# Attention phase: the ScalarE waits that guard reuse of the transposed-probability slots, for the sample tile and the prompt tiles

A Trainium2 kernel in raw Bass, reviewed for correctness before it was run.

## The reference

~~~python
import jax, jax.numpy as jnp
from jax import lax
import numpy as np
D_MODEL = 1024
BATCH = 1
SEQ = 1024
DEPTH = 2
DEC_BATCH = 8
DEC_SEQ = 16
PAST_LEN = 512
CHUNK = 64
N_MIXERS = 2
N_A = (DEPTH + 1) // 2
N_B = DEPTH // 2
A_HEADS = 16
A_KV_HEADS = 4
A_HEAD_DIM = D_MODEL // A_HEADS
A_GROUP = A_HEADS // A_KV_HEADS
IDX_HEADS = 8
IDX_DIM = 64
TOPK_MAX = 256
Q_BLOCK = 128
A_SPLITS = [A_HEADS * A_HEAD_DIM, A_KV_HEADS * A_HEAD_DIM, A_KV_HEADS * A_HEAD_DIM,
            IDX_HEADS * IDX_DIM, IDX_DIM, IDX_HEADS]
A_IN = sum(A_SPLITS)
GLA_HEADS = 4
GLA_DK = D_MODEL // 2 // GLA_HEADS
GLA_DV = D_MODEL // GLA_HEADS
GLA_RANK = 16
GLA_TAU = 16.0
GLA_CHUNK = 64
B_SPLITS = [GLA_HEADS * GLA_DK, GLA_HEADS * GLA_DK, GLA_HEADS * GLA_DV, D_MODEL, GLA_RANK]
B_IN = sum(B_SPLITS)
D_FF = 4 * D_MODEL
EPS = 1e-6
kernel_name = 'dsa_gla_streaming_encoder_step'
def rmsnorm(x, g):
    xf = x.astype(jnp.float32)
    y = xf * lax.rsqrt(jnp.mean(xf * xf, axis=-1, keepdims=True) + EPS)
    return (y * g.astype(jnp.float32)).astype(x.dtype)
def split_cols(h, sizes):
    offs = np.cumsum(sizes)[:-1].tolist()
    return jnp.split(h, offs, axis=-1)
def sq_relu_mlp(x, w_up, w_down):
    return jnp.square(jax.nn.relu(x @ w_up)) @ w_down
def dsa_project(x, w_in):
    B, T, _ = x.shape
    q, k, v, qi, ki, wt = split_cols(x @ w_in, A_SPLITS)
    return (q.reshape(B, T, A_KV_HEADS, A_GROUP, A_HEAD_DIM),
            k.reshape(B, T, A_KV_HEADS, A_HEAD_DIM),
            v.reshape(B, T, A_KV_HEADS, A_HEAD_DIM),
            qi.reshape(B, T, IDX_HEADS, IDX_DIM), ki, wt)
def dsa_attend(q, qi, wt, q_pos, k, v, ki, topk):
    L = k.shape[1]
    s = jnp.einsum('bqhd,bld->bqhl', qi, ki).astype(jnp.float32) * (IDX_DIM ** -0.5)
    w = wt.astype(jnp.float32) * (IDX_HEADS ** -0.5)
    score = jnp.einsum('bqhl,bqh->bql', jax.nn.relu(s), w)
    limit = (q_pos // CHUNK + 1) * CHUNK
    adm = jnp.arange(L)[None, :] < limit[:, None]
    score = jnp.where(adm[None], score, -jnp.inf)
    _, idx = lax.top_k(score, topk)
    valid = idx < limit[None, :, None]
    k_sel = jax.vmap(lambda kk, ii: kk[ii])(k, idx)
    v_sel = jax.vmap(lambda vv, ii: vv[ii])(v, idx)
    logits = jnp.einsum('bqhgd,bqjhd->bqhgj', q, k_sel).astype(jnp.float32) * (A_HEAD_DIM ** -0.5)
    logits = jnp.where(valid[:, :, None, None, :], logits, -jnp.inf)
    p = jax.nn.softmax(logits, axis=-1).astype(v.dtype)
    o = jnp.einsum('bqhgj,bqjhd->bqhgd', p, v_sel)
    return o.reshape(o.shape[0], o.shape[1], A_HEADS * A_HEAD_DIM)
def dsa_prompt(x, w_in, w_o):
    B, S, _ = x.shape
    q, k, v, qi, ki, wt = dsa_project(x, w_in)
    topk = min(TOPK_MAX, S // 4)
    nb = S // Q_BLOCK
    def blocks(a):
        return jnp.moveaxis(a.reshape((B, nb, Q_BLOCK) + a.shape[2:]), 1, 0)
    pos = jnp.arange(S, dtype=jnp.int32).reshape(nb, Q_BLOCK)
    o = lax.map(lambda a: dsa_attend(a[0], a[1], a[2], a[3], k, v, ki, topk),
                (blocks(q), blocks(qi), blocks(wt), pos))
    o = jnp.moveaxis(o, 0, 1).reshape(B, S, A_HEADS * A_HEAD_DIM)
    return o @ w_o, k, v, ki
def dsa_sample(x, c_k, c_v, c_ki, w_in, w_o):
    B, T, _ = x.shape
    q, k, v, qi, ki, wt = dsa_project(x, w_in)
    past = c_k.shape[1]
    k_all = jnp.concatenate([c_k.astype(k.dtype), k], axis=1)
    v_all = jnp.concatenate([c_v.astype(v.dtype), v], axis=1)
    ki_all = jnp.concatenate([c_ki.astype(ki.dtype), ki], axis=1)
    topk = min(TOPK_MAX, (past + T) // 4)
    pos = past + jnp.arange(T, dtype=jnp.int32)
    o = dsa_attend(q, qi, wt, pos, k_all, v_all, ki_all, topk)
    return o @ w_o, k, v, ki
def gla_project(x, w_in, w_a2, b_a):
    B, T, _ = x.shape
    q, k, v, g, a = split_cols(x @ w_in, B_SPLITS)
    la = jax.nn.log_sigmoid((a @ w_a2 + b_a).astype(jnp.float32)) / GLA_TAU
    shp = (B, T, GLA_HEADS, GLA_DK)
    return (q.reshape(shp).astype(jnp.float32) * (GLA_DK ** -0.5),
            k.reshape(shp).astype(jnp.float32),
            v.reshape(B, T, GLA_HEADS, GLA_DV).astype(jnp.float32),
            la.reshape(shp), g)
def gla_chunk(S0, q, k, v, la):
    C = q.shape[1]
    b = jnp.cumsum(la, axis=1)
    causal = jnp.tril(jnp.ones((C, C), dtype=bool))
    diff = b[:, :, None] - b[:, None, :]
    decay = jnp.exp(jnp.where(causal[None, :, :, None, None], diff, -jnp.inf))
    A = jnp.einsum('bthk,bshk,btshk->bhts', q, k, decay)
    o = (jnp.einsum('bthk,bhkv->bthv', q * jnp.exp(b), S0)
         + jnp.einsum('bhts,bshv->bthv', A, v))
    bC = b[:, -1]
    S1 = (jnp.exp(bC)[..., None] * S0
          + jnp.einsum('bshk,bshv->bhkv', k * jnp.exp(bC[:, None] - b), v))
    return S1, o
def gla_output(o, g, norm_g, w_o):
    B, T = o.shape[0], o.shape[1]
    o = rmsnorm(o, norm_g).reshape(B, T, GLA_HEADS * GLA_DV)
    o = o * jax.nn.silu(g.astype(jnp.float32))
    return o.astype(g.dtype) @ w_o
def gla_prompt(x, w_in, w_a2, b_a, norm_g, w_o):
    B, S, _ = x.shape
    q, k, v, la, g = gla_project(x, w_in, w_a2, b_a)
    n = S // GLA_CHUNK
    def chunks(a):
        return jnp.moveaxis(a.reshape((B, n, GLA_CHUNK) + a.shape[2:]), 1, 0)
    S0 = jnp.zeros((B, GLA_HEADS, GLA_DK, GLA_DV), jnp.float32)
    S_fin, o = lax.scan(lambda s, xs: gla_chunk(s, xs[0], xs[1], xs[2], xs[3]), S0,
                        (chunks(q), chunks(k), chunks(v), chunks(la)))
    o = jnp.moveaxis(o, 0, 1).reshape(B, S, GLA_HEADS, GLA_DV)
    return gla_output(o, g, norm_g, w_o), S_fin.astype(x.dtype)
def gla_sample(x, state, w_in, w_a2, b_a, norm_g, w_o):
    q, k, v, la, g = gla_project(x, w_in, w_a2, b_a)
    S1, o = gla_chunk(state.astype(jnp.float32), q, k, v, la)
    return gla_output(o, g, norm_g, w_o), S1.astype(x.dtype)
def setup_inputs(seed: int = 0) -> dict:
    key = jax.random.key(seed)
    ks = jax.random.split(key, 20)
    f32 = jnp.float32
    nrm = lambda k, shp, s: jax.random.normal(k, shp, f32) * s
    return {
        'x_prompt': nrm(ks[0], (BATCH, SEQ, D_MODEL), 1.0),
        'x_sample': nrm(ks[1], (DEC_BATCH, DEC_SEQ, D_MODEL), 1.0),
        'cache_k': nrm(ks[2], (N_A, DEC_BATCH, PAST_LEN, A_KV_HEADS, A_HEAD_DIM), 1.0),
        'cache_v': nrm(ks[3], (N_A, DEC_BATCH, PAST_LEN, A_KV_HEADS, A_HEAD_DIM), 1.0),
        'cache_kidx': nrm(ks[4], (N_A, DEC_BATCH, PAST_LEN, IDX_DIM), 1.0),
        'state_gla': nrm(ks[5], (N_B, DEC_BATCH, GLA_HEADS, GLA_DK, GLA_DV), 1.0),
        'norm_mix': 1.0 + nrm(ks[6], (DEPTH, D_MODEL), 0.01),
        'norm_ffn': 1.0 + nrm(ks[7], (DEPTH, D_MODEL), 0.01),
        'norm_final': 1.0 + nrm(ks[8], (D_MODEL,), 0.01),
        'a_w_in': nrm(ks[9], (N_A, D_MODEL, A_IN), D_MODEL ** -0.5),
        'a_w_o': nrm(ks[10], (N_A, A_HEADS * A_HEAD_DIM, D_MODEL), (A_HEADS * A_HEAD_DIM) ** -0.5),
        'b_w_in': nrm(ks[11], (N_B, D_MODEL, B_IN), D_MODEL ** -0.5),
        'b_w_a2': nrm(ks[12], (N_B, GLA_RANK, GLA_HEADS * GLA_DK), GLA_RANK ** -0.5),
        'b_b_a': nrm(ks[13], (N_B, GLA_HEADS * GLA_DK), 0.1),
        'b_norm': 1.0 + nrm(ks[14], (N_B, GLA_DV), 0.01),
        'b_w_o': nrm(ks[15], (N_B, GLA_HEADS * GLA_DV, D_MODEL), (GLA_HEADS * GLA_DV) ** -0.5),
        'ffn_w_up': nrm(ks[16], (DEPTH, D_MODEL, D_FF), D_MODEL ** -0.5),
        'ffn_w_down': nrm(ks[17], (DEPTH, D_FF, D_MODEL), D_FF ** -0.5),
    }
def reference(x_prompt, x_sample, cache_k, cache_v, cache_kidx, state_gla,
              norm_mix, norm_ffn, norm_final, a_w_in, a_w_o,
              b_w_in, b_w_a2, b_b_a, b_norm, b_w_o, ffn_w_up, ffn_w_down):
    hp, hs = x_prompt, x_sample
    kp_l, vp_l, ip_l, sp_l = [], [], [], []
    ks_l, vs_l, is_l, ss_l = [], [], [], []
    for i in range(DEPTH):
        j = i // N_MIXERS
        up = rmsnorm(hp, norm_mix[i])
        us = rmsnorm(hs, norm_mix[i])
        if i % N_MIXERS == 0:
            mp, k1, v1, i1 = dsa_prompt(up, a_w_in[j], a_w_o[j])
            ms, k2, v2, i2 = dsa_sample(us, cache_k[j], cache_v[j], cache_kidx[j], a_w_in[j], a_w_o[j])
            kp_l.append(k1); vp_l.append(v1); ip_l.append(i1)
            ks_l.append(k2); vs_l.append(v2); is_l.append(i2)
        else:
            mp, s1 = gla_prompt(up, b_w_in[j], b_w_a2[j], b_b_a[j], b_norm[j], b_w_o[j])
            ms, s2 = gla_sample(us, state_gla[j], b_w_in[j], b_w_a2[j], b_b_a[j], b_norm[j], b_w_o[j])
            sp_l.append(s1); ss_l.append(s2)
        hp = hp + mp
        hs = hs + ms
        hp = hp + sq_relu_mlp(rmsnorm(hp, norm_ffn[i]), ffn_w_up[i], ffn_w_down[i])
        hs = hs + sq_relu_mlp(rmsnorm(hs, norm_ffn[i]), ffn_w_up[i], ffn_w_down[i])
    y_prompt = rmsnorm(hp, norm_final)
    y_sample = rmsnorm(hs, norm_final)
    k_prompt = jnp.stack(kp_l)
    v_prompt = jnp.stack(vp_l)
    kidx_prompt = jnp.stack(ip_l)
    gla_prompt_state = jnp.stack(sp_l)
    k_sample = jnp.stack(ks_l)
    v_sample = jnp.stack(vs_l)
    kidx_sample = jnp.stack(is_l)
    gla_sample_state = jnp.stack(ss_l)
    return (y_prompt, y_sample, k_prompt, v_prompt, kidx_prompt, gla_prompt_state,
            k_sample, v_sample, kidx_sample, gla_sample_state)
_drawn_inputs = setup_inputs
def setup_inputs(seed=0):
    import zlib
    import numpy as np
    out = dict(_drawn_inputs(seed))
    spreads = {}
    factors = {}
    for name, (base, spread) in spreads.items():
        noise = np.random.default_rng([zlib.crc32(name.encode()), seed]).standard_normal(out[name].shape)
        drawn = base * np.exp(spread * noise) if base else spread * noise
        out[name] = __import__('jax').numpy.asarray(drawn.astype(out[name].dtype))
    for name, factor in factors.items():
        out[name] = (out[name] * factor).astype(out[name].dtype)
    return out
~~~

## The kernel before

This version deadlocked:

~~~text
DeadlockException: Deadlock detected!
simulate(): machine quiescent with 17 timeline(s) still parked — deadlock:
  core 0 I-20954: parked on DeviceAcquire { device: Engine { engine: DVE, component: WAIT_STAGE }, role: OTHER, parts: DeviceParts { mask: 65535, mode: 0 } }
  core 0 I-3747: parked on SemWait { wait: SyncWait { sync_type: semaphore, id: 133, ant_name: Some("att_pv_done"), wait_mode: sem_ge_imm, wait_value: Some(2), wait_reg: None }, receive_overhead_ns: 0 }
  core 0 I-3841: parked on SemWait { wait: SyncWait { sync_type: semaphore, id: 131, ant_name: Some("att_turned"), wait_mode: sem_ge_imm, wait_value: Some(9), wait_reg: None }, receive_overhead_ns: 35 }
  core 0 I-3843: parked on DeviceAcquire { device: Engine { engine: Pool, component: WAIT_STAGE }, role: OTHER, parts: DeviceParts { mask: 65535, mode: 0 } }
  core 0 I-3845: parked on DeviceAcquire { device: Engine { engine: Pool, component: WAIT_STAGE }, role: OTHER, parts: DeviceParts { mask: 65535, mode: 0 } }
  core 0 I-3847: parked on DeviceAcquire { device: Engine { engine: Pool, component: WAIT_STAGE }, role: OTHER, parts: DeviceParts { mask: 65535, mode: 0 } }
  core 0 I-3849: parked on DeviceAcquire { device: Engine { engine: Pool, component: WAIT_STAGE }, role: OTHER, parts: DeviceParts { mask: 65535, mode: 0 } }
  core 0 I-3851: parked on DeviceAcquire { device: Engine { engine: Pool, component: WAIT_STAGE }, role: OTHER, parts: DeviceParts { mask: 65535, mode: 0 } }
[cut]
~~~

Parts that the change does not touch are left out, as marked.

~~~python
from contextlib import ExitStack
import numpy as np
import concourse.bass as bass
from concourse import mybir
F32 = mybir.dt.float32
F32R = mybir.dt.float32r
U32 = mybir.dt.uint32
BF16 = mybir.dt.bfloat16
F16 = mybir.dt.float16
ACT = mybir.ActivationFunctionType
ALU = mybir.AluOpType
AX = mybir.AxisListType
P = 128
D = 1024
KB = D // P
SEQ, DEC_B, DEC_T, PAST = 1024, 8, 16, 512
NT_P = SEQ // P
NT = NT_P + 1
TOK = NT * P
GRP = 3
NG = NT // GRP
GW = GRP * P
HEADS, KVH, HD = 16, 4, 64
IH, ID = 8, 64
TOPK_P, TOPK_S = 256, (PAST + DEC_T) // 4
CHUNK = 64
A_IN = HEADS * HD + 2 * KVH * HD + IH * ID + ID + IH
GH, DK, DV, RANK = 4, 128, 256, 16
TAU = 16.0
B_IN = 2 * GH * DK + GH * DV + D + RANK
FF = 4 * D
CW = 256
EPS = 1e-6
FILL = -3.0e38
MARK = -3.2e38
CUT = -3.1e38
NEG = -1.0e30
LEVELS = (64, 32, 16, 8, 4, 2, 1)
def bc(ap, n):
    return ap.rearrange("(a n) -> a n", a=1).broadcast_to([P, n])
class Block:
# ... lines 42 to 51 left out
    def sb(self, name, shape, dt=F32):
        return self.ctx.enter_context(self.nc.sbuf_tensor(f"{self.name}_{name}", shape, dt))
    def ps(self, name, shape, dt=F32):
        return self.ctx.enter_context(self.nc.psum_tensor(f"{self.name}_{name}", shape, dt))
    def sem(self, name):
        self.sems.append(self.nc.alloc_semaphore(f"{self.name}_{name}"))
        return self.sems[-1]
class Shared:
    def __init__(self, nc, ctx, name, ident, weights=True):
        def sb(what, shape, dt=F32):
            return ctx.enter_context(nc.sbuf_tensor(f"{name}_{what}", shape, dt))
# ... lines 63 to 70 left out
class TokenStage:
    XS = 4
# ... lines 73 to 116 left out
    def act_sumsq(self, e, t):
        if self.normed:
# ... lines 119 to 121 left out
            e.activation(self.junk[:, :], self.tile(t), ACT.Square, accum_out=self.ss[:, t:t + 1])\
# ... lines 123 to 140 left out
    def dve_norm(self, e, t):
        if self.normed:
# ... lines 143 to 151 left out
            e.scalar_tensor_tensor(self.u[:, t % 2, :], self.tile(t), self.rstd[:, t:t + 1], self.g[:, :],
# ... lines 153 to 160 left out
    def pe_transpose(self, e, t):
# ... lines 162 to 165 left out
        src = self.u[:, t % 2, :] if self.normed else self.tile(t)
# ... lines 167 to 182 left out
TERMS = ((0, 0), (0, 1), (1, 0))
class Gemm:
    NB = 4
    def __init__(self, b, sh, chunks, preset, slot0=0, h=None, residual=None, next_w=None, acc_ring=4):
# ... lines 187 to 206 left out
        for ci, c in enumerate(chunks):
            M = c["w"].shape[1]
# ... lines 209 to 261 left out
    def act_w_hi(self, act, ci):
        if ci > len(self.chunks) or (ci == len(self.chunks) and self.next_w is None):
            return
        M = self.width(ci)
# ... lines 266 to 269 left out
    def pool_w_lo(self, pool, ci):
        if ci > len(self.chunks) or (ci == len(self.chunks) and self.next_w is None):
            return
        M = self.width(ci)
# ... lines 274 to 358 left out
def gemm_phase(nc, name, sh, chunks, preset=False, slot0=0, src_dram=None, gamma=None, residual=None, h=None, next_w=None,
               next_gamma=None, spill=()):
    with Block(nc, name) as b:
# ... lines 362 to 370 left out
        NCH = len(chunks)
# ... lines 372 to 490 left out
def mlp_phase(nc, name, sh, h, w_up, w_down, next_gamma, next_w=None, y=None):
    NCH = FF // CW
    FB = CW // P
    UU = NG * FB
    DU = NT * (D // 512)
# ... lines 496 to 650 left out
CHOICE = list(range(T0, NT_P))[::-1]
NUMBER = {t: x for x, t in enumerate(CHOICE)}
ROUNDS = TOPK_P // 8
SEARCHED = (7, 6)
BITS = 32
BIG = 3.4e38
SCORE_AT = {t: sum((i + 1) * P for i in range(T0, t)) for t in range(T0, NT_P + 1)}
# ... lines 658 to 727 left out
class Found:
    PARTS = 5
# ... lines 730 to 740 left out
    def dve_part(self, dve, i, part):
        t = SEARCHED[i]
        L = (t + 1) * P
# ... lines 744 to 769 left out
def project_and_score_phase(nc, name, sh, chunks, slot0, qiT, wt, ki_out, score, cache_ki, ki_new, same_frame, s_bias, found):
    L_S, PB, CR = PAST + DEC_T, PAST // P, 3
    PAD = (-TOPK_S) % 8
    S_ROUNDS = (TOPK_S + PAD) // 8
    with Block(nc, name) as b:
# ... lines 775 to 780 left out
        RR = 3
# ... lines 782 to 800 left out
        FIRST = 6
# ... lines 802 to 810 left out
        PE_COST = {"s_new": 0.2, "s_turn": 0.5, "s_dots": 1.0}
# ... lines 812 to 889 left out
        with nc.Block() as block:
# ... lines 891 to 957 left out
            def _(pe):
# ... lines 959 to 972 left out
                for kind, t, ih in plan:
                    if kind == "unit":
                        gm.pe_unit(pe, t)
                    elif kind == "index":
# ... lines 977 to 979 left out
                        L = (t + 1) * P
# ... lines 981 to 1016 left out
            def _(act):
# ... lines 1018 to 1039 left out
                for kind, t, ih in plan:
# ... lines 1041 to 1052 left out
                    if kind == "index":
                        L = (t + 1) * P
# ... lines 1055 to 1126 left out
def attention_phase(nc, name, ident, qT, k_out, v_out, score, cache_k, cache_v, k_new, v_new, s_bias, rows_table, o, found, begun):
    SAMPLE = NT_P
    ORDER = [SAMPLE, 7, 6, 5, 4, 1, 3, 0, 2]
    PROMPT = [t for t in ORDER if t != SAMPLE]
    GH4 = HEADS // KVH
    PAIRS, PB, L_S = KVH // 2, PAST // P, PAST + DEC_T
    assert DEC_B * PAIRS == HEADS
    SR = 3
    N = NT * HEADS
    tile_at = lambda n: ORDER[n // HEADS]
    start_of = {t: HEADS * i for i, t in enumerate(ORDER)}
    prompt_no = {t: i for i, t in enumerate(PROMPT)}
    length = lambda n: L_S if tile_at(n) == SAMPLE else (tile_at(n) + 1) * P
    stream = lambda n: ((n - start_of[SAMPLE]) // PAIRS, n % PAIRS)
    assert start_of[SAMPLE] == 0
    NQ = (N - HEADS) // GH4
    quad_at = lambda q: HEADS + GH4 * q
    VALUES_AT = {quad_at(q) + 6 + 2 * half: (q, half) for q in range(NQ) for half in range(2)}
    OUT_AT, BACK_AT, FINISH_AT = ({quad_at(q) + later: q for q in range(NQ)} for later in (9, 10, 11))
    def quad(q):
        return q % (HEADS // GH4) // 2, q % 2
    def head(n):
        pair, y = quad((n - HEADS) // GH4)
        return (2 * pair + n % GH4 // 2) * GH4 + 2 * y + n % 2
    PREP = {n: r for r, n in enumerate((3, 5, 6, 8, 9, 11, 12, 14))}
# ... lines 1152 to 1163 left out
    prep_at = {i: r for r, i in prep_bank.items()}
    probs_slot = lambda n: 2 * SR + n % 2 if n < HEADS else n % (2 * SR + 2)
    def outs(g):
        first = start_of[SAMPLE] // GH4
        return g + max(0, min(g - first, HEADS // GH4))
    STORES = lambda t: PAIRS * 2 * GH4 if t == SAMPLE else 1
    def stored_before(i):
# ... lines 1171 to 1173 left out
    PARTS = {}
    for i, t in enumerate(SEARCHED):
        for part in range(Found.PARTS):
            PARTS[(1, 2, 4, 7, 10)[part] if i == 0 else HEADS + 2 * part] = (i, part)
    rounds_at = []
    for n in range(N):
# ... lines 1180 to 1183 left out
    with Block(nc, name) as b:
# ... lines 1185 to 1188 left out
        k_hi, k_lo = b.sb("k_hi", [P, KVH, SEQ], F32R), b.sb("k_lo", [P, KVH, SEQ], F32R)
        q_in, q_split = b.sb("q_in", [P, 2, HEADS, P]), b.sb("q_split", [P, 2, HEADS, P], F32R)
        q_s, q_new = b.sb("q_streams", [P, PAIRS, DEC_B, P]), b.sb("q_new", [P, PAIRS, GH4, P])
        PR = 2 * SR + 2
# ... lines 1193 to 1200 left out
        LR = 4
# ... lines 1202 to 1215 left out
        qk_done, masked, exp_done = b.sem("qk_done"), b.sem("masked"), b.sem("exp_done")
        turned, turned_out, pv_done = b.sem("turned"), b.sem("turned_out"), b.sem("pv_done")
        values_done, oT_out, turned_back = b.sem("values_done"), b.sem("oT_out"), b.sem("turned_back")
        rden_done, o_done = b.sem("rden_done"), b.sem("o_done")
        o_stored = [b.sem("o_stored0"), b.sem("o_stored1")]
        with nc.Block() as block:
            @block.sync
            def _(sp):
# ... lines 1224 to 1232 left out
                def load_stream(s):
# ... lines 1234 to 1237 left out
                    if s >= SR:
                        sp.wait_ge(pv_done, last + 1)
                    sp.dma_start(cv[:, s % SR, :, :], cache_v[s].rearrange("(k p) c -> p k c", p=P)).then_inc(cv_in[s % SR], 16)
                sp.dma_start(rows_raw[:, :, :], rows_table).then_inc(rows_in, 16)
# ... lines 1242 to 1260 left out
                for i, t in enumerate(ORDER):
                    if t != SAMPLE and prompt_no[t] + 2 < NT_P:
                        load_q(prompt_no[t] + 2)
                    sp.wait_ge(o_done, outs(KVH * (i + 1)))
                    if t != SAMPLE:
                        sp.dma_start(o[t * P:(t + 1) * P, :], ot[:, i % 2, :]).then_inc(o_stored[i % 2], 16)
                        continue
                    rows = o[SEQ:TOK, :].rearrange("(s t) (a c) -> a t s c", t=DEC_T, a=PAIRS)
                    for r in range(2):
                        for g in range(GH4):
                            p0, c0 = r * HD + g * DEC_T, (r * GH4 + g) * HD
                            tile = ot[p0:p0 + DEC_T, i % 2, :].rearrange("p (s a d) -> p s a d", a=PAIRS, d=HD)
                            for a in range(PAIRS):
                                sp.dma_start(rows[a][:, :, c0:c0 + HD], tile[:, :, a, :]).then_inc(o_stored[i % 2], 16)
                for i in range(2):
                    sp.wait_ge(o_stored[i], 16 * sum(STORES(ORDER[j]) for j in range(i, NT, 2)))
            @block.gpsimd
            def _(pool):
                pool.memset(q_s[:, :, :, :], 0.0).then_inc(qs_zero, 1)
                pool.memset(open_[:, :, :], 0.0).then_inc(opened, 1)
                pool.memset(none[:, :], 0.0).then_inc(opened, 1)
                pool.wait_ge(opened, 2)
                for t in range(T0):
                    pool.memset(open_[0:CHUNK, t, (t + 1) * P - CHUNK:(t + 1) * P], NEG).then_inc(opened, 1)
                pool.wait_ge(opened, 2 + T0)
                pool.wait_ge(k_loaded, 16)
                for r in range(NT_P):
                    if r >= 2:
                        pool.wait_ge(turned, prep_bank[r - 2] + 1)
                    pool.tensor_copy(twice[:, r % 2, :, :, :], kin[:, r, :, :].unsqueeze(2).broadcast_to([P, KVH, 2, HD]))\
                        .then_inc(k_doubled, 1)
                pool.wait_ge(k_doubled, NT_P)
                for x in range(NT_P):
                    pool.wait_ge(q_hi_done, x + 1)
                    pool.tensor_tensor(q_split[HD:P, x % 2, :, :], q_in[HD:P, x % 2, :, :],
                                       q_split[HD:P, x % 2, :, :].bitcast(F32), ALU.subtract).then_inc(q_lo_done, 1)
            @block.tensor
            def _(pe):
                def bank_free(i):
                    if i >= 2:
                        pe.wait_ge(turned_out, i - 1)
                        if i - 2 in prep_at:
                            pe.wait_ge(k_lo_done, prep_at[i - 2] + 1)
                pe.wait_ge(new_in, 16)
                for pair in range(PAIRS):
                    mm = pe.transpose(psT[:, 0, pair * P:(pair + 1) * P], nk[:, pair * P:(pair + 1) * P], ident[:, :])
                mm.then_inc(turned, 1)
                def turn_prompt_keys(r):
                    i = prep_bank[r]
                    bank_free(i)
                    pe.wait_ge(k_doubled, r + 1)
                    for v in range(KVH):
                        mm = pe.transpose(psT[:, i % 2, v * P:(v + 1) * P], twice[:, r % 2, v, :, :].rearrange("p r d -> p (r d)"), ident[:, :])
                    mm.then_inc(turned, 1)
                def turn_keys(n):
                    (s, pair), i = stream(n), key_bank[n]
                    bank_free(i)
                    pe.wait_ge(ck_in[s % SR], 16 * (s // SR + 1))
                    for k in range(PB):
                        mm = pe.transpose(psT[:, i % 2, k * P:(k + 1) * P], ck[:, s % SR, k, pair * P:(pair + 1) * P],
                                          ident[:, :])
                    mm.then_inc(turned, 1)
                def logits(n):
                    t, L, hd = tile_at(n), length(n), n % HEADS
                    if n >= 2:
                        pe.wait_ge(masked, n - 1)
                    if t == SAMPLE:
                        s, pair = stream(n)
                        pe.wait_ge(turned_out, key_bank[n] + 1)
                        if n == 0:
                            pe.wait_ge(qs_done, 2 * PAIRS)
                            pe.wait_ge(rows_done, 1)
                        H = L // 2
                        for j in range(2):
                            pe.matmul(slot[:, n % 2, j, 0:H], rows_of[:, s, :], s_bias[:, j * H:(j + 1) * H], start=True, stop=False)
                        for j, c0, rhs in ((0, 0, ckT[:, n % 2, 0:H]), (1, 0, ckT[:, n % 2, H:PAST]),
                                           (1, PAST - H, nkT[:, pair, s * DEC_T:(s + 1) * DEC_T])):
                            mm = pe.matmul(slot[:, n % 2, j, c0:c0 + rhs.shape[1]], q_s[:, pair, s, :], rhs,
                                           start=False, stop=(j == 0 or c0 > 0))
                    else:
                        x, k, hd = prompt_no[t], 1 if L <= 512 else 2, head(n)
                        if n == start_of[t]:
                            pe.wait_ge(q_lo_done, x + 1)
                        if n == start_of[PROMPT[0]]:
                            pe.wait_ge(k_lo_done, NT_P)
                        for j in range(k):
                            cols = slice(j * L // k, (j + 1) * L // k)
                            for y, keys in enumerate((k_hi, k_lo)):
                                mm = pe.matmul(slot[:, n % 2, j, 0:L // k], q_split[:, x % 2, hd, :],
                                               keys[:, hd // GH4, cols], start=(y == 0), stop=(y == 1))
                    mm.then_inc(qk_done, 1)
                def turn(n):
                    pe.wait_ge(exp_done, n + 1)
                    for x, i in enumerate(bank_of[n]):
                        bank_free(i)
                        for j, c0 in enumerate(range(4 * x * P, min(4 * (x + 1) * P, length(n)), P)):
                            w = min(P, length(n) - c0)
                            mm = pe.transpose(psT[0:w, i % 2, j * P:(j + 1) * P], lg[:, n % LR, c0:c0 + w], ident[:, :])
                        mm.then_inc(turned, 1)
                def stream_values(n):
                    dst = pv[:, n // GH4 % 2, n % GH4 * P:(n % GH4 + 1) * P]
                    pe.wait_ge(turned_out, bank_of[n][-1] + 1)
                    if n >= 2 * GH4 and n % GH4 == 0:
                        pe.wait_ge(o_done, outs(n // GH4 - 1))
                    s, pair = stream(n)
                    pe.wait_ge(cv_in[s % SR], 16 * (s // SR + 1))
                    if n == 0:
                        pe.wait_ge(new_v_in, 16)
                    for k in range(PB):
                        pe.matmul(dst, probs_T[:, probs_slot(n), k * P:(k + 1) * P],
                                  cv[:, s % SR, k, pair * P:(pair + 1) * P], start=(k == 0), stop=False)
                    pe.matmul(dst, probs_T[0:DEC_T, probs_slot(n), PAST:PAST + P], nv[:, s, pair * P:(pair + 1) * P],
                              start=False, stop=True).then_inc(pv_done, 1)
                def values(q, half):
                    n0, (pair, _) = quad_at(q), quad(q)
                    J = tile_at(n0) + 1
                    if half == 0:
                        pe.wait_ge(turned_out, bank_of[n0 + GH4 - 1][-1] + 1)
                        if q < 2:
                            pe.wait_ge(o_done, outs(HEADS // GH4 + q - 1))
                        if q == 0:
                            pe.wait_ge(v_loaded, 16)
                    for j in range(J * half // 2, J * (half + 1) // 2):
                        for r in range(2):
                            v, s0 = 2 * pair + r, probs_slot(n0 + 2 * r)
                            mm = pe.matmul(pv[r * HD:(r + 1) * HD, q % 2, 0:2 * P], vin[:, j, v * HD:(v + 1) * HD],
                                           probs_T[:, s0:s0 + 2, j * P:(j + 1) * P], start=(j == 0), stop=(j == J - 1))
                    if half == 1:
                        mm.then_inc(values_done, 1)
                def turn_back(q):
                    pe.wait_ge(oT_out, q + 1)
                    if q >= 2:
                        pe.wait_ge(o_done, outs(HEADS // GH4 + q - 1))
                    for x in range(2):
                        mm = pe.transpose(pv[:, q % 2, (2 + x) * P:(3 + x) * P], oT[:, q % 2, x * P:(x + 1) * P], ident[:, :])
                    mm.then_inc(turned_back, 1)
                for n in range(-1, N + 8):
                    if n + 1 in key_bank:
                        turn_keys(n + 1)
                    if n in PREP:
                        turn_prompt_keys(PREP[n])
                    if 0 <= n < N:
                        logits(n)
                    if 2 <= n < N + 2:
                        turn(n - 2)
                    if 3 <= n < HEADS + 3:
                        stream_values(n - 3)
                    if n in VALUES_AT:
                        values(*VALUES_AT[n])
                    if n in BACK_AT:
                        turn_back(BACK_AT[n])
            @block.scalar
            def _(act):
                def q_hi(x):
                    act.wait_ge(q_loaded[x % 2], 32 * (x // 2 + 1))
                    if x >= 2:
                        act.wait_ge(qk_done, start_of[PROMPT[x - 2]] + HEADS)
                    act.activation(q_split[:, x % 2, :, :], q_in[:, x % 2, :, :], ACT.Copy).then_inc(q_hi_done, 1)
                act.wait_ge(rows_in, 16)
                act.activation(rows_of[:, :, :], rows_raw[:, :, :], ACT.Copy).then_inc(rows_done, 1)
                act.wait_ge(turned, 1)
                act.activation(nkT[:, :, :], psT[:, 0, 0:PAIRS * P].rearrange("p (a n) -> p a n", n=P), ACT.Copy)\
                    .then_inc(turned_out, 1)
                act.wait_ge(qs_in, 16 * KVH)
                act.wait_ge(qs_zero, 1)
                for r in range(2):
                    for pair in range(PAIRS):
                        half = slice(r * HD, (r + 1) * HD)
                        act.activation(q_s[half, pair, :, half].rearrange("p b (g t) -> p g b t", t=DEC_T),
                                       q_new[half, pair, :, :].rearrange("p g (b t) -> p g b t", t=DEC_T), ACT.Copy)\
                            .then_inc(qs_done, 1)
                def prompt_keys_hi(r):
                    i = prep_bank[r]
                    act.wait_ge(turned, i + 1)
                    act.activation(k_hi[:, :, r * P:(r + 1) * P], psT[:, i % 2, :].rearrange("p (v n) -> p v n", v=KVH),
                                   ACT.Copy).then_inc(turned_out, 1)
                def keys_out(n):
                    i = key_bank[n]
                    act.wait_ge(turned, i + 1)
                    if n >= 2:
                        act.wait_ge(qk_done, n - 1)
                    act.activation(ckT[:, n % 2, :], psT[:, i % 2, :], ACT.Copy).then_inc(turned_out, 1)
                def turn_out(n):
                    for x, i in enumerate(bank_of[n]):
                        act.wait_ge(turned, i + 1)
                        if 2 <= n < HEADS:
                            act.wait_ge(pv_done, n - 1)
                        elif n < HEADS + 2 * GH4:
                            act.wait_ge(pv_done, HEADS)
                        else:
                            act.wait_ge(values_done, (n - HEADS) // GH4 - 1)
                        c0, c1 = 4 * x * P, min(4 * (x + 1) * P, length(n))
                        rows = P if (c1 - c0) % P == 0 else c1 - c0
                        cols = max(c1 - c0, P)
                        act.activation(probs_T[0:rows, probs_slot(n), c0:c0 + cols], psT[0:rows, i % 2, 0:cols], ACT.Copy)\
                            .then_inc(turned_out, 1)
                def oT_copy(q):
                    act.wait_ge(values_done, q + 1)
                    if q >= 2:
                        act.wait_ge(turned_back, q - 1)
                    act.activation(oT[:, q % 2, :], pv[:, q % 2, 0:2 * P], ACT.Copy).then_inc(oT_out, 1)
                for n in range(-1, N + 6):
                    if n + 1 in key_bank:
                        keys_out(n + 1)
                    if n in PREP:
                        prompt_keys_hi(PREP[n])
                    if n == 9:
                        q_hi(0)
                    if n == 11:
                        q_hi(1)
                    if 2 <= n < N + 2:
                        turn_out(n - 2)
                    if n in OUT_AT:
                        oT_copy(OUT_AT[n])
                    if 0 <= n < N:
                        t, L = tile_at(n), length(n)
                        act.wait_ge(masked, n + 1)
                        if n >= 4 * GH4:
                            act.wait_ge(rden_done, n // GH4 - 3)
                        x = lg[:, n % LR, 0:L]
                        act.activation(x, x, ACT.Exp, bias=nm[:, n % 4:n % 4 + 1], scale=-1.0,
                                       accum_out=den[:, n // GH4 % 4, n % GH4:n % GH4 + 1]).then_inc(exp_done, 1)
                        if n % HEADS == HEADS - 1 and t != SAMPLE and prompt_no[t] + 2 < NT_P:
                            q_hi(prompt_no[t] + 2)
            @block.vector
            def _(dve):
                def prompt_keys_lo(r):
                    i, cols = prep_bank[r], slice(r * P, (r + 1) * P)
                    dve.wait_ge(turned_out, i + 1)
                    dve.tensor_tensor(k_lo[:, :, cols], psT[:, i % 2, :].rearrange("p (v n) -> p v n", v=KVH),
                                      k_hi[:, :, cols].bitcast(F32), ALU.subtract).then_inc(k_lo_done, 1)
                def finish(g):
                    i, x = g // KVH, g % KVH
                    dve.wait_ge(exp_done, GH4 * (g + 1))
                    dve.reciprocal(rden[:, g % 2, :], den[:, g % 4, :]).then_inc(rden_done, 1)
                    dve.wait_ge(rden_done, g + 1)
                    if x == 0 and stored_before(i):
                        dve.wait_ge(o_stored[i % 2], stored_before(i))
                    if ORDER[i] == SAMPLE:
                        dve.wait_ge(pv_done, GH4 * (g + 1))
                        dst = ot[:, i % 2, x * GH4 * HD:(x + 1) * GH4 * HD].rearrange("p (h d) -> p h d", d=HD)
                        by = rden[:, g % 2, :].unsqueeze(2).broadcast_to([P, GH4, HD])
                        for r in range(2):
                            half = slice(r * HD, (r + 1) * HD)
                            src = pv[half, g % 2, :].rearrange("p (h c) -> p h c", h=GH4)
                            dve.tensor_tensor(dst[half], src[:, :, half], by[half], ALU.mult).then_inc(o_done, 1)
                    else:
                        q = g - HEADS // GH4
                        dve.wait_ge(turned_back, q + 1)
                        pair, y = quad(q)
                        dst = ot[:, i % 2, :].rearrange("p (a r y x d) -> p a r y x d", a=PAIRS, r=2, y=2, x=2)[:, pair, :, y, :, :]
                        by = rden[:, g % 2, :].rearrange("p (r x) -> p r x", r=2).unsqueeze(3).broadcast_to([P, 2, 2, HD])
                        dve.tensor_tensor(dst, pv[:, q % 2, 2 * P:4 * P].rearrange("p (x r d) -> p r x d", x=2, r=2), by, ALU.mult)\
                            .then_inc(o_done, 1)
                for n in range(N + 8):
                    if n < N:
                        t, L = tile_at(n), length(n)
                        if n in PREP:
                            prompt_keys_lo(PREP[n])
                        dve.wait_ge(qk_done, n + 1)
                        if n == start_of[t] and (t < T0 or t == SAMPLE):
                            dve.wait_ge(opened, 2 + T0)
                        if n == start_of[t] and t in SEARCHED:
                            dve.wait_ge(fo.bias_done, SEARCHED.index(t) + 1)
                        if n == start_of[t] and t in late:
                            dve.wait_ge(ch.bias_done, late.index(t) + 1)
                        if n >= LR:
                            dve.wait_ge(turned, bank_of[n - LR][-1] + 1)
                            dve.wait_ge(exp_done, n - LR + 1)
                        bias = open_[:, t, 0:L] if t < T0 else ch.scores(t) if t != SAMPLE else None
                        bias = none[:, :].unsqueeze(1).broadcast_to([P, 2, L // 2]) if t == SAMPLE else pieces(bias, L)
                        dve.tensor_tensor_reduce(pieces(lg[:, n % LR, 0:L], L), pieces(slot[:, n % 2, :, :], L),
                                                 bias, -1.0, -FILL, ALU.add, ALU.min,
                                                 nm[:, n % 4:n % 4 + 1]).then_inc(masked, 1)
                        if n in PARTS:
                            fo.dve_part(dve, *PARTS[n])
                        for tt in rounds_at[n]:
                            ch.dve_round(dve, tt)
                    if GH4 <= n < HEADS + GH4 and n % GH4 == GH4 - 1:
                        finish(n // GH4 - 1)
                    if n in FINISH_AT:
                        finish(HEADS // GH4 + FINISH_AT[n])
def same_frame_table():
    m = np.zeros((2, P, DEC_B, P), np.float32)
    for s in range(DEC_B):
        for x in range(P // DEC_T):
            for f in range(DEC_T):
                m[0, x * DEC_T + f, s, s * DEC_T + f] = 1.0
                m[1, s * DEC_T + f, s, x * DEC_T + f] = 1.0
    return m
def project_and_level_phase(nc, name, sh, chunks, slot0, qT, kT, aT, w_a2, b_a, masks, starts, ends, A_d, qe_d, kdT_d):
    HW = GH * P
    NL = len(LEVELS)
    XR = 3
    with Block(nc, name) as b:
        gm = Gemm(b, sh, chunks, True, slot0)
        mask, start = b.sb("mask", [P, NL + 1, P]), b.sb("start", [P, 2, HW])
        wa, a = b.sb("wa", [RANK + 1, HW]), b.sb("a", [RANK + 1, 2, P])
        q, k = b.sb("q", [P, 2, GH, P]), b.sb("k", [P, 2, GH, P])
        az, ez, lz = b.sb("az", [P, HW]), b.sb("ez", [P, HW]), b.sb("lz", [P, HW])
        la, bcum = b.sb("la", [P, HW]), b.sb("b", [P, 2, HW])
        dist, dec = b.sb("dist", [P, 2, HW]), b.sb("dec", [P, 2, HW])
        X, A = b.sb("X", [P, XR, HW]), b.sb("A", [P, 2, HW])
        e_b, d_end, e_end = b.sb("e_b", [P, HW]), b.sb("d_end", [P, HW]), b.sb("e_end", [P, HW])
        qe, kd, kdT = b.sb("qe", [P, 2, HW]), b.sb("kd", [P, HW]), b.sb("kdT", [P, 2, HW])
        G = b.ps("G", [P, 2, 512])
        zp, tp = b.ps("z", [P, 512]), b.ps("tp", [P, 512])
        const_in, wa_in, ones_done = b.sem("const_in"), b.sem("wa_in"), b.sem("ones_done")
        in_a, in_qk = [b.sem("in_a0"), b.sem("in_a1")], [b.sem("in_qk0"), b.sem("in_qk1")]
        z_done, abs_done, ez_done, lz_done = b.sem("z_done"), b.sem("abs_done"), b.sem("ez_done"), b.sem("lz_done")
        la_done, b_done, eb_done = b.sem("la_done"), b.sem("b_done"), b.sem("eb_done")
        dist_done, dec_done, x_done = b.sem("dist_done"), b.sem("dec_done"), b.sem("x_done")
        g_done, g_out = b.sem("g_done"), b.sem("g_out")
        dend_done, eend_done = b.sem("dend_done"), b.sem("eend_done")
        qe_done, kd_done = b.sem("qe_done"), b.sem("kd_done")
        kd_turned, kdT_done, ends_done = b.sem("kd_turned"), b.sem("kdT_done"), b.sem("ends_done")
        A_stored, qe_stored = [b.sem("A_stored0"), b.sem("A_stored1")], [b.sem("qe_stored0"), b.sem("qe_stored1")]
        kdT_stored = [b.sem("kdT_stored0"), b.sem("kdT_stored1")]
        def levels_of(t):
            return [i for i, w in enumerate(LEVELS) if t < NT_P or 2 * w <= DEC_T]
        level_list = [(t, i) for t in range(NT) for i in levels_of(t)]
        product_list = [(t, i) for t in range(NT) for i in [NL] + levels_of(t)]
        lev_no = {x: n for n, x in enumerate(level_list)}
        g_no = {x: m for m, x in enumerate(product_list)}
        last_lev = {t: lev_no[t, levels_of(t)[-1]] for t in range(NT)}
        last_g = {t: g_no[t, levels_of(t)[-1]] for t in range(NT)}
        units, plan = list(gm.units), []
        def step(*what):
            plan.append(what)
        def unit():
            if units:
                step("unit", units.pop(0))
        def prepare(n, upto):
            if n < len(level_list):
                for what in ("dist", "decay", "operands")[:upto]:
                    step(what, n)
        unit(), step("z", 0), unit(), step("log", 0), step("sums", 0)
        prepare(0, 3), unit(), prepare(1, 3), prepare(2, 2), unit()
        for t in range(NT):
            for x, i in enumerate([NL] + levels_of(t)):
                if x >= 1:
                    prepare(lev_no[t, i] + 3, 2)
                    if lev_no[t, i] + 2 < len(level_list):
                        step("operands", lev_no[t, i] + 2)
                if x == 1:
                    step("from_start", t), step("to_end", t)
                if x == 3:
                    step("decayed", t)
                if x == 4:
                    step("turn", t)
                if t + 1 < NT and x in (2, 3, 4):
                    step({2: "z", 3: "log", 4: "sums"}[x], t + 1)
                step("product", t, i)
                unit()
            step("turned", t), step("store", t)
        while units:
            unit()
        def halves(x, w):
            return x.rearrange("p (n two w) -> p n two w", two=2, w=w)
        with nc.Block() as block:
            @block.sync
            def _(sp):
                def load(t):
                    i, cols = t % 2, slice(t * P, (t + 1) * P)
                    if t >= 2:
                        sp.wait_ge(z_done, t - 1)
                    sp.dma_start(a[0:RANK, i, :], aT[:, cols]).then_inc(in_a[i], 16)
                    if t >= 2:
                        sp.wait_ge(x_done, 2 * (last_lev[t - 2] + 1))
                        sp.wait_ge(kd_done, t - 1)
                        sp.wait_ge(qe_done, t - 1)
                        sp.wait_ge(g_done, g_no[t - 2, NL] + 1)
# ... lines 1633 to 1825 left out
ST_ORDER = (0, 1, 2, NT_P, 3, 4, 5, 6, 7)
ST_PLACE = {t: i for i, t in enumerate(ST_ORDER)}
ST_STREAMS = {3: (0,), 4: (1, 2), 5: (3, 4), 6: (5, 6), 7: (7,)}
def state_phase(nc, name, sh, A_d, qe_d, kdT_d, v, g, ends, b_norm, state, stream_of, prompt_state, sample_state):
    HW = GH * P
    R = 3
# ... lines 1832 to 2063 left out
def encoder(nc, x_prompt, x_sample, cache_k, cache_v, cache_kidx, state_gla, norm_mix, norm_ffn, norm_final,
# ... lines 2065 to 2076 left out
    def dram(name, rows, cols):
        return nc.dram_tensor(name, (rows, cols), F32, kind="Internal").ap()
# ... lines 2079 to 2093 left out
    with ExitStack() as ctx:
        ident = ctx.enter_context(nc.sbuf_tensor("ident", [P, P], F32))
        ident_in = ctx.enter_context(nc.semaphore("ident_in"))
# ... lines 2097 to 2102 left out
        QW, KW, IW = HEADS * HD, KVH * HD, IH * ID
# ... lines 2104 to 2111 left out
        with ExitStack() as scope:
            score = scope.enter_context(nc.sbuf_tensor("score", [P, SCORE_AT[NT_P]], F32))
            s_bias = scope.enter_context(nc.sbuf_tensor("s_bias", [P, PAST + DEC_T], BF16))
            found = scope.enter_context(nc.sbuf_tensor("found", [P, len(SEARCHED)], U32))
# ... lines 2116 to 2122 left out
        HK = GH * DK
# ... lines 2124 to 2128 left out
        ends = ctx.enter_context(nc.sbuf_tensor("ends", [P, GH * (NT_P + DEC_B)], F32))
        with ExitStack() as scope:
            sh = Shared(nc, scope, "mid", ident)
            with ExitStack() as inner:
                h = inner.enter_context(nc.sbuf_tensor("h0", [P, NT, D], F32))
# ... lines 2134 to 2145 left out
        h = ctx.enter_context(nc.sbuf_tensor("h1", [P, NT, D], F32))
# ... lines 2147 to 2149 left out
INPUTS = ["x_prompt", "x_sample", "cache_k", "cache_v", "cache_kidx", "state_gla", "norm_mix", "norm_ffn",
          "norm_final", "a_w_in", "a_w_o", "b_w_in", "b_w_a2", "b_b_a", "b_norm", "b_w_o", "ffn_w_up", "ffn_w_down"]
OUTPUTS = [(1, SEQ, D), (DEC_B, DEC_T, D), (1, 1, SEQ, KVH, HD), (1, 1, SEQ, KVH, HD), (1, 1, SEQ, ID),
           (1, 1, GH, DK, DV), (1, DEC_B, DEC_T, KVH, HD), (1, DEC_B, DEC_T, KVH, HD), (1, DEC_B, DEC_T, ID),
           (1, DEC_B, GH, DK, DV)]
def kernel(**inputs):
# ... lines 2156 to 2162 left out
    args = [nc.dram_tensor(name, a.shape, mybir.dt.from_np(a.dtype), kind="ExternalInput").ap()
            for name, a in feed.items()]
    args += [nc.dram_tensor(f"out_{i}", shape, F32, kind="ExternalOutput").ap() for i, shape in enumerate(OUTPUTS)]
# ... lines 2166 to 2169 left out
~~~

## The change

`turn_out` copies transposed probabilities from PSUM into the ring `probs_T`, and must not overwrite a slot that the value matmuls still read. The change sorts the waits by tile kind. Sample heads wait for the value product two heads earlier, and the first two wait for nothing because their slots are fresh. The first eight prompt heads wait for all sample products, and later ones wait for the quad that last held the slot.

~~~diff
--- before.py
+++ after.py
@@ -1442,10 +1442,11 @@
                     act.activation(ckT[:, n % 2, :], psT[:, i % 2, :], ACT.Copy).then_inc(turned_out, 1)
                 def turn_out(n):
                     for x, i in enumerate(bank_of[n]):
                         act.wait_ge(turned, i + 1)
-                        if 2 <= n < HEADS:
-                            act.wait_ge(pv_done, n - 1)
+                        if n < HEADS:
+                            if n >= 2:
+                                act.wait_ge(pv_done, n - 1)
                         elif n < HEADS + 2 * GH4:
                             act.wait_ge(pv_done, HEADS)
                         else:
                             act.wait_ge(values_done, (n - HEADS) // GH4 - 1)
~~~

## The check

The check is the build for the chip, then a run in the instruction-level simulator with its race detector on. The run must end, and the outputs must be finite and agree with the reference within bounds. The ways it can end:

A. it passes
B. a data race: two accesses to the same memory (SBUF, PSUM or DRAM) that nothing orders, a PSUM bank conflict among them
C. a semaphore race: a wait that different increments can meet, or an increment or clear that is not ordered with a wait and can change what the wait sees
D. deadlock or hang: instructions wait on each other for ever, whether the build finds the cycle, the simulator stops, or the run times out
E. NaN or inf turns up in an output or on the way
F. wrong values: finite, but they differ from the reference by more than the check allows
G. a read of memory that was never written or still holds another tile's data, or an access out of bounds
H. the build refuses the kernel: no space, an operand or instruction that the hardware rules do not allow, or a check of the builder such as low-precision accumulation
I. the chip stops the program with an error

## The review, before the run

**The changed wait.** Under the old condition, n = 0 and 1 fell into the `elif` and waited for `pv_done >= 16`. `stream_values(0)` itself needs `turn_out(0)`, so that was a cycle. It fits the parked list: SP at `pv_done >= 2` (stream 3) and Pool at `turned >= 9`. Now n = 0 and 1 wait only for `turned`. Their slots, `2 * SR + n % 2` = 6 and 7, have no earlier reader.

**Slot reuse.**
- Sample n ≥ 2: `pv_done >= n-1` means `stream_values(n-2)`, the last reader of the slot, is done.
- n = 16..23 use slots 0..7 and wait for 16. ScalarE reaches `turn_out(16)` in trip 18. `stream_values(15)` is in PE trip 18 and needs `turn_out(15)` from trip 17. No cycle.
- n = 24 needs `values_done >= 1`, issued in PE trip 24, while ScalarE asks in trip 26. In general n0+8 waits for quad q itself.

**PSUM turn banks.**
- Numbering: bank 0 holds the new keys, keys 0..3 take 1..4, `turn(0)` takes 5 and 6, keys 4 takes 7, prep 0 takes 8. This agrees with the reported 9.
- PE and ScalarE both go keys, prep, turn within a trip.
- `bank_free` needs bank i-2 out, plus `k_lo_done` after a prep bank. In a prep trip VectorE subtracts before its `qk_done` wait, so PE does not wait on itself.

**Other rings, closed.**
- `lg` and `nm`: waits on `turned` of n-4 and on `exp_done >= n-3`.
- `den`: exp n needs `finish(n//4-4)`, which is VectorE trip n-5 or earlier for prompt groups.
- `oT`: `turned_back >= q-1`. `ot`: `stored_before(i)` at x == 0.
- `o_done` counts two per sample group and one per quad. `outs(3)=6` and `outs(4)=8` free the two `pv` banks for quads 0 and 1.
- `q_split`: `qk_done` of the tile two back before `q_hi`, then `q_lo_done` before the matmul.
- Trip ends: the last BACK is 150, OUT 149 and FINISH 151, all inside their ranges.

**Layout.** `values` gives [64 d, 2×128 queries] per r, in separate partition halves. `turn_back` gives columns (x r d). `finish` reads them as r, x, d against `rden` (r x), and `n % 4 = 2r + x` matches `head(n)` and the `ot` view (a r y x d). For J = 1, half 0 is empty and half 1 carries both start and stop. The sample tail writes and reads `probs_T[0:16, slot, 512:640]`. No uninitialised read found.

**Accumulation flags.** r = 0 and r = 1 start in different quadrants. Between the halves of quad q, `turn_back(q-1)` touches the other bank. The PSUM page of the Trainium skill says a first matmul clears bits over its bank and the written quadrants only, so neither group disturbs the other.

**Least trusted place.** `values(q)` writes columns 0:256 of bank q%2, while `finish(q-2)` reads columns 256:512 of the same bank. For q ≥ 2 there is no `o_done` wait in `values`; that wait sits in the later `turn_back`.
- Up to q = 30, `logits` in the same trip waits for a `masked` increment that VectorE issues after that `finish`.
- For q = 31, `values` runs in trips 146 and 148, after the last `logits`. `finish` of quad 29 runs in VectorE trip 143 after its `masked` increment, so no semaphore orders the two.
- The columns are disjoint. In time, exp, transposes and a ScalarE copy lie between them, so an overlap is unlikely. Only a checker that judges whole banks by order would object.

**Second doubt.** The SP load order for q tiles 0 and 1 is not shown. `q_hi(0)` runs in ScalarE trip 9, so that load must not sit behind stream 6 or 7, whose `cv` waits need `pv_done` 8 or 10.

**Build and numerics.** The earlier version reached the simulator, and only waits changed. Arithmetic is untouched, though the quad value path has not yet been seen to run to the end.

Chances: A 0.65, B 0.13, C 0.02, D 0.09, E 0.01, F 0.06, G 0.02, H 0.01, I 0.01.

Forecast: A

## The result

The version failed with a data race.

~~~text
PsumBankConflict: PSUM bank conflict (core 0): PE WRITE(att_pv) and the earlier DVE READ(att_pv) both use PSUM bank 7, partitions 0-31, and nothing orders them: the earlier instruction is DVE instruction #900 and engine PE is only synchronized with DVE instructions through #898. Two engines may not access one 2048-byte PSUM bank within the same 32-partition quadrant at the same time, reads included and whether or not their bytes overlap (here partitions 0-127 on DVE and 0-63 on PE): the bank is one single-ported RAM per partition and the hardware does not arbitrate. On trn2 the NEFF runs to completion and NRT reports TRAINIUM_NC_ERROR_TYPE_PSUM_COLLISION (NRT_EXEC_COMPLETED_WITH_ERR, code 1004), a colliding read can return corrupted data and a colliding Activation or DVE write is mostly dropped; measured for every pairing of a PE write, an Activation read or write and a DVE read or write in one block, clean across quadrants and across banks. Order the two with a semaphore wait, or put them on different banks. (neuron-cc's scheduler fences such pairs, in a pass concourse does not run; Tile serializes the accesses to each PSUM bank.)
Prior Instruction I-8739 : DVE TensorTensor wait:S[att_turned_back]>=30 out=[dt.float32@att_o_tile_set+128:[[2048, 128], [256, 2], [1, 128]]] in=[dt.float32@att_pv_set+768:[[1024, 128], [64, 2], [128, 2], [1, 64]], dt.float32@att_rden_set+4:[[8, 128], [1, 4], [0, 64]]] op=AluOpType.mult  update:S[att_o_done]++1
Current Instruction I-6232 :  PE Matmult wait:S[att_turned_out]>=249 out=[dt.float32@att_pv_set+512:[[1024, 64], [1, 256]]] in=[dt.float32@att_probs_T_set+4096:[[8192, 128], [1024, 2], [1, 128]], dt.float32@att_v_in_set+128:[[2048, 128], [1, 64]]] start_tensor_calc=True stop_tensor_calc=False tile_size=(128, 64) tile_position=(0, 0) 
~~~

## The repair

A later version passed the same check. Against the failing version:

~~~diff
--- before.py
+++ after.py
@@ -1370,33 +1370,30 @@
                         pe.matmul(dst, probs_T[:, probs_slot(n), k * P:(k + 1) * P],
                                   cv[:, s % SR, k, pair * P:(pair + 1) * P], start=(k == 0), stop=False)
                     pe.matmul(dst, probs_T[0:DEC_T, probs_slot(n), PAST:PAST + P], nv[:, s, pair * P:(pair + 1) * P],
                               start=False, stop=True).then_inc(pv_done, 1)
                 def values(q, half):
                     n0, (pair, _) = quad_at(q), quad(q)
                     J = tile_at(n0) + 1
                     if half == 0:
                         pe.wait_ge(turned_out, bank_of[n0 + GH4 - 1][-1] + 1)
-                        if q < 2:
-                            pe.wait_ge(o_done, outs(HEADS // GH4 + q - 1))
+                        pe.wait_ge(o_done, outs(HEADS // GH4 + q - 1))
                         if q == 0:
                             pe.wait_ge(v_loaded, 16)
                     for j in range(J * half // 2, J * (half + 1) // 2):
                         for r in range(2):
                             v, s0 = 2 * pair + r, probs_slot(n0 + 2 * r)
                             mm = pe.matmul(pv[r * HD:(r + 1) * HD, q % 2, 0:2 * P], vin[:, j, v * HD:(v + 1) * HD],
                                            probs_T[:, s0:s0 + 2, j * P:(j + 1) * P], start=(j == 0), stop=(j == J - 1))
                     if half == 1:
                         mm.then_inc(values_done, 1)
                 def turn_back(q):
                     pe.wait_ge(oT_out, q + 1)
-                    if q >= 2:
-                        pe.wait_ge(o_done, outs(HEADS // GH4 + q - 1))
                     for x in range(2):
                         mm = pe.transpose(pv[:, q % 2, (2 + x) * P:(3 + x) * P], oT[:, q % 2, x * P:(x + 1) * P], ident[:, :])
                     mm.then_inc(turned_back, 1)
                 for n in range(-1, N + 8):
                     if n + 1 in key_bank:
                         turn_keys(n + 1)
                     if n in PREP:
                         turn_prompt_keys(PREP[n])
                     if 0 <= n < N:
~~~

## Which parts matter

Each of these was run through the same check:

- only the part of the repair at lines 1379 to 1380 (from `if q < 2:`) of the failing version: passed the check
- only the part of the repair at lines 1392 to 1393 (from `if q >= 2:`) of the failing version: failed with a data race, as before

## Why

**The fault.** It lies in `values`, which the change did not touch. The old deadlock had kept the simulator from getting this far. `values` writes `pv[r * HD:(r + 1) * HD, q % 2, 0:2 * P]`. `finish` reads `pv[:, q % 2, 2 * P:4 * P]`, the other half of the same bank. Before it starts quad q, `values` waits for an earlier read of that bank only under `if q < 2:`. For larger q the wait on `o_done` stands only in `turn_back`, which comes after both halves of `values(q)`.

**Which quad.**
- The DVE instruction waits for `att_turned_back` >= 30. `finish` waits for `q + 1`, so this is quad 29.
- The PE instruction waits for `att_turned_out` >= 249. The turn banks are 1 for the new keys, 16 stream keys, 8 prompt-key banks, 32 for the sample heads (two each) and 4·32 + 4·16 = 192 for the prompt heads. The sum is 249, so the wait is for the last bank of head 143, and the quad is 31.
- Its output at `att_pv_set+512` is bank index 1, and the read at `+768` is the upper half of the same one. `start_tensor_calc=True stop_tensor_calc=False` fits half 0 of tile 2, where J = 3 and only j = 0 runs.

**Why nothing orders them.**
- `values(q, 0)` is in PE trip 22 + 4q. `finish` of quad q-2 is in VectorE trip 19 + 4q.
- While `logits(22 + 4q)` exists, it waits for `masked` >= 21 + 4q. That count is reached in VectorE trip 20 + 4q, after the read. So from quad 2 to quad 30 the order came by accident.
- Quad 31 falls in trip 146, and the last `logits` is n = 143. The last `turn`, in trip 145, waits for the exp of head 143, which follows `masked` of VectorE trip 143.
- In that VectorE trip the code issues the masking, then the reciprocal, then the multiply of quad 29. This fits "only synchronized with DVE instructions through #898" against a read that is #900.
- `turn_back(31)` does wait for quad 29, but in PE trip 150. `values(31)` runs in trips 146 and 148. `turn_back(30)`, in trip 146, comes after `values` and covers only quad 28.

**The repair.** It makes `pe.wait_ge(o_done, outs(HEADS // GH4 + q - 1))` unconditional in `values`. For q = 31 this is outs(34) = 38: eight increments from the sample groups plus thirty from quads 0 to 29. The multiply that reads the bank carries the `o_done` increment itself, so this is a true order and not a way to quiet the checker. The run with only lines 1379 to 1380 passed.

It adds no cycle. The read in VectorE trip 19 + 4q needs `turn_back(q - 2)` in PE trip 18 + 4q and `logits(19 + 4q)`, both before PE trip 22 + 4q. The passing run agrees.

Removing the wait from `turn_back` cures nothing. Alone it failed with a data race, as before. With the first part in place that wait is redundant, because PE has already waited for the same value in `values(q, 0)`.

**Not settled.** The message shows a missing order. It does not show whether the two accesses would meet in time. The run of the version before stopped at its deadlock, so it did not show the race.

## On a chip

It can do harm if the two overlap in time. The PSUM page of the Trainium skill reports that a TensorE write and a VectorE read in one bank and quadrant raise `PSUM_COLLISION`, even on disjoint columns, and that the read mostly returns wrong data. Whether quad 31's matmul would catch quad 29's read on silicon is shown nowhere; the checker objects to the missing order alone.

## The review in hindsight

The review named the cause exactly and chose another letter. Under the least trusted place it counted quad 31 in trips 146 and 148, quad 29's `finish` in VectorE trip 143 after its `masked` increment, and concluded that "no semaphore orders the two". The run confirms the pair and the missing order, and the trip numbers follow from the code.

The step that went wrong came next: "The columns are disjoint. In time, exp, transposes and a ScalarE copy lie between them, so an overlap is unlikely. Only a checker that judges whole banks by order would object."

The check is such a checker. It runs with the race detector on, and a case for unordered accesses that names PSUM bank conflicts was on the list. Disjoint columns are no defence either, since the PSUM page the review itself cited says to guard by bank and quadrant, not by address. Likely timing is not an order. Having found no line that closed the suspicion, the review should have put most of its weight on B instead of 0.13.

Its other findings, on the cured deadlock, the slot reuse and the `o_done` counts, are not contradicted by the run.

## What to carry to other kernels

When a PSUM bank is split by columns between a matmul output and an engine's read, place the wait for the old read before the first write to any part of the bank. Check the last trips of a pipelined loop separately: an order that comes from another stage's wait, here `logits` on `masked`, ends when that stage runs out. After a deadlock is cured, check the code beyond it as if it were new, because the deadlocked run did not reach it.
